# A change to a kernel

A Trainium2 kernel in Tile for eight cores. Each change is traced through the code before it is run; then its result is given, and at the end why.

## The inputs

From the reference program:

~~~python
D_MODEL = 1024
BATCH = 1
SEQ = 512
DEPTH = 2
GRID_W = 64
CTX_LEN = 256
N_MIXERS = 2
N_SSD_LAYERS = (DEPTH + 1) // 2
N_POOL_LAYERS = DEPTH // 2
EPS = 1e-6
SSD_D_INNER = 2 * D_MODEL
SSD_HEAD_DIM = 64
SSD_HEADS = SSD_D_INNER // SSD_HEAD_DIM
SSD_GROUPS = 8
SSD_HPG = SSD_HEADS // SSD_GROUPS
SSD_STATE = 128
SSD_CONV = 5
SSD_CHUNK = 128
SSD_BC_DIM = SSD_GROUPS * SSD_STATE
SSD_CONV_DIM = SSD_D_INNER + 2 * SSD_BC_DIM
SSD_IN_DIM = SSD_D_INNER + SSD_CONV_DIM + 2 * SSD_HEADS
POOL_WINDOWS = (2, 4, 8, 16)
POOL_GROUPS = len(POOL_WINDOWS)
POOL_GROUP_DIM = D_MODEL // POOL_GROUPS
PEER_HEADS = 8
PEER_NKEYS = 128
PEER_EXPERTS = PEER_NKEYS * PEER_NKEYS
PEER_DKEY = 256
PEER_HALF = PEER_DKEY // 2
PEER_TOPK = 16
PEER_BLOCK = 128
kernel_name = 'hybrid_ssd_pool_peer_dit'
~~~

The reference program's inputs, by name, type and shape, before any split over the cores:

~~~text
x: bfloat16 [1, 512, 1024]
c: bfloat16 [1, 1024]
ctx: bfloat16 [1, 256, 1024]
c_ctx: bfloat16 [1024]
mod_w: bfloat16 [2, 1024, 6144]
mod_b: bfloat16 [2, 6144]
norm_w: bfloat16 [2, 2, 1024]
ssd_in_w: bfloat16 [1, 1024, 6208]
ssd_conv_w: bfloat16 [1, 5, 4096]
ssd_conv_b: bfloat16 [1, 4096]
ssd_dt_bias: bfloat16 [1, 2, 32]
ssd_a_log: bfloat16 [1, 2, 32]
ssd_d: bfloat16 [1, 32]
ssd_norm_w: bfloat16 [1, 2048]
ssd_out_w: bfloat16 [1, 2048, 1024]
pool_w: bfloat16 [1, 4, 256, 256]
pool_scale: bfloat16 [1, 1024]
peer_q_w: bfloat16 [2, 1024, 2048]
peer_keys: bfloat16 [2, 8, 2, 128, 128]
peer_u: bfloat16 [2, 16384, 1024]
peer_v: bfloat16 [2, 16384, 1024]
final_norm_w: bfloat16 [1024]
~~~

## The kernel

This version passes the check below. Parts that the changes do not touch are left out, as marked.

~~~python
import numpy as np
import ml_dtypes
import concourse.bass as bass
from concourse import mybir
# ... lines 5 to 10 stand in the diff
RG = [list(range(8))]
EPS = 1e-6
ds = bass.ds
NPB = ml_dtypes.bfloat16
# ... lines 15 to 17 left out
def _consts():
    ident = np.eye(128, dtype=np.float32)
    iota = np.tile(np.arange(128, dtype=np.float32)[None], (128, 1))
    s = np.arange(128)[:, None]
# ... lines 22 to 40 stand in the diff
    for g, k in enumerate((2, 4, 8, 16)):
        lo = k // 2
        hi = k - 1 - lo
        def win(n):
            m = np.zeros((n, n), np.float32)
            for t in range(n):
                a, b = max(t - lo, 0), min(t + hi + 1, n)
                m[t, a:b] = 1.0 / (b - a)
            return m
        rw, cw = win(8), win(64)
# ... lines 51 to 57 stand in the diff
    if dbg is None:
# ... lines 59 to 66 stand in the diff
    x, ctx = ins["x"], ins["ctx"]
    cp = tc.sbuf_pool(name="const", bufs=1)
    wp = tc.sbuf_pool(name="wts", bufs=1)
    pp = tc.psum_pool(name="ps", bufs=1)
    with cp as cpool, wp as wpool, pp as psum:
        def mm_ps(shape=(128, 512), dt=F32, tag="mm", bufs=4):
            return psum.tile(list(shape), dt, name=tag, tag=tag, bufs=bufs)
        def tp_ps(shape, dt=BF):
# ... lines 75 to 131 stand in the diff
                    T.matmul(me_ps[:, c, :], lhsT=mw0[:, c, k, :], rhs=scb[:, :, k], start=(k == 0), stop=(k == 7))
            me = cpool.tile([128, 4], F32, name="me")
            V.tensor_tensor(out=me[:].rearrange("p (c v) -> p c v", v=2), in0=me_ps[:],
                            in1=vc[:, 48:50].unsqueeze(2).to_broadcast([128, 2, 2]), op=OP.add)
            with tc.collective(replica_groups=RG, shared_outs=[mallc[:]], sems=1) as cc:
# ... lines 137 to 150 stand in the diff
                (rv,) = cc.sems
                inc = cc.remote_dma_broadcast_einops(mall[:], ml_sb[:], remote_sem=rv, repeat="R p f -> S p R f")
                cc.wait_inc(rv, inc, acquire=[mall[:]])
        def mcol(l, c):
# ... lines 155 to 161 stand in the diff
        V.tensor_copy(xT[:], xo_ps[:])
        UT = wpool.tile([128, 8, 2048], BF, name="UT")
        KT = wpool.tile([128, 16, 128], BF, name="KT")
        W = {}
        def load_v(l):
            VW = wpool.tile([128, 16, 1024], BF, name="VW", tag="QV")
            W["V"] = VW
            vv = ins["peer_v"][l].rearrange("(e p) d -> p e d", p=128)
            for j in range(4):
                SY.dma_start(out=VW[:, j * 4:(j + 1) * 4, :], in_=vv[:, j * 4:(j + 1) * 4, :])
        def load_peer(l):
            kn = wpool.tile([128, 16, 128], BF, name="kn")
            SY.dma_start(out=kn[:], in_=ins["peer_keys"][l].rearrange("h k n c -> n (h k) c"))
            QW = wpool.tile([128, 8, 2048], BF, name="QW", tag="QV")
            W["Q"] = QW
            SY.dma_start(out=QW[:], in_=ins["peer_q_w"][l].rearrange("(k p) n -> p k n", p=128))
            for j in range(2):
                kp = tp_ps([128, 8, 128])
                for i in range(8):
                    T.transpose(kp[:, i, :], kn[:, j * 8 + i, :], identb)
                S.copy(KT[:, j * 8:(j + 1) * 8, :], kp[:])
            uv = ins["peer_u"][l].rearrange("(e p) d -> p e d", p=128)
            for e in range(16):
                un = wpool.tile([128, 1024], BF, name="un", bufs=3)
                SY.dma_start(out=un[:], in_=uv[:, e, :])
                up = tp_ps([128, 8, 128])
                for k in range(8):
                    T.transpose(up[:, k, :], un[:, k * 128:(k + 1) * 128], identb)
                if e % 2 == 0:
# ... lines 191 to 207 stand in the diff
                V.tensor_tensor(out=hx[:], in0=hx[:], in1=vc[:, 32:40].unsqueeze(2).to_broadcast([128, 8, 64]), op=OP.mult)
                hb = pool.tile([128, 8, 64], BF, name="hb")
                V.tensor_copy(hb[:], hx[:])
                return hb, hx
            gs = pool.tile([128, 8], F32, name="gs")
            V.scalar_tensor_tensor(out=gs[:], in0=mcol(l, scale_c), scalar=1.0, in1=nw(l, n), op0=OP.add, op1=OP.mult)
            V.tensor_tensor(out=hx[:], in0=hx[:], in1=gs[:].unsqueeze(2).to_broadcast([128, 8, 64]), op=OP.mult)
            hb = pool.tile([128, 8, 64], BF, name="hb")
            shb = mcol(l, shift_c).unsqueeze(2).to_broadcast([128, 8, 64])
            if want_f32:
                V.tensor_tensor(out=hx[:], in0=hx[:], in1=shb, op=OP.add)
                V.tensor_copy(hb[:], hx[:])
            else:
                V.tensor_tensor(out=hb[:], in0=hx[:], in1=shb, op=OP.add)
            return hb, hx
        with tc.sbuf_pool(name="ssd", bufs=1) as sp:
            hvf = sp.tile([8, 4], F32, name="hvf")
            cc_ = sp.tile([8, 768], F32, name="cc_")
            ub = sp.tile([8, 512], BF, name="ub")
# ... lines 227 to 229 left out
            cctx = sp.tile([128, 3, 256], BF, name="cctx")
            sz = sp.tile([128, 2, 512], BF, name="sz")
            with tc.sbuf_pool(name="ssdb", bufs=1) as sb:
# ... lines 233 to 262 stand in the diff
                    V.scalar_tensor_tensor(out=gsc[:], in0=mallc[:, :, 3], scalar=1.0, in1=nw(0, 0), op0=OP.add, op1=OP.mult)
# ... lines 264 to 275 stand in the diff
                        T.matmul(dp[0:8, 0:n], lhsT=iwdt[:, k].rearrange("p d h -> p (d h)"), rhs=hT[:, k, o:o + n],
                                 start=(k == 0), stop=(k == 7))
                    V.tensor_scalar(dtr[:, o:o + n], dp[0:8, 0:n], hvf[:, 0:1], None, OP.add)
                e1 = sb.tile([8, 768], F32, name="e1")
                S.activation(e1[:], dtr[:], AF.Abs)
                S.activation(e1[:], e1[:], AF.Exp, scale=-1.0)
                S.activation(e1[:], e1[:], AF.Ln, bias=1.0)
                dt = sb.tile([8, 768], F32, name="dt")
                V.scalar_tensor_tensor(out=dt[:], in0=dtr[:], scalar=0.0, in1=e1[:], op0=OP.max, op1=OP.add)
                ac = sb.tile([8, 1], F32, name="ac")
# ... lines 286 to 303 stand in the diff
                S.activation(w6[:], w6[:], AF.Exp)
                V.tensor_tensor(out=w6[:], in0=w6[:], in1=dt[:].rearrange("p (c l) -> p c l", l=128), op=OP.mult)
                u4 = sb.tile([8, 4, 128], F32, name="u4")
                V.tensor_tensor(out=u4[:], in0=tu[:, 0:4].unsqueeze(2).to_broadcast([8, 4, 128]), in1=c6[:, 0:4], op=OP.add)
                S.activation(ub[:], u4[:].rearrange("p c l -> p (c l)"), AF.Exp)
                et = sb.tile([8, 6], F32, name="et")
                S.activation(et[:], tot[:], AF.Exp)
# ... lines 311 to 317 stand in the diff
                T.matmul(eb_ps[:], lhsT=one8[:], rhs=etd[:].rearrange("p a b -> p (a b)"), start=True, stop=True)
                V.tensor_copy(etb[:].rearrange("p a b -> p (a b)"), eb_ps[:])
                dw_ps = sm_ps([128, 2, 6, 8])
                for c in range(6):
                    T.transpose(dw_ps[:, 0, c, :], dt[:, c * 128:(c + 1) * 128], identf[0:8, 0:8])
                    T.transpose(dw_ps[:, 1, c, :], w6[:, c, :], identf[0:8, 0:8])
                V.tensor_copy(dwt[:], dw_ps[:])
                dbg("dwt", dwt[:])
                diag = sb.tile([128, 20, 128], BF, name="diag")
                for i in range(20):
                    V.tensor_scalar(diag[:, i, :], identb, vc[:, 64 + i:65 + i], None, OP.mult)
                px = sb.tile([128, 4, 516], BF, name="px")
                pc = sb.tile([128, 3, 260], BF, name="pc")
                V.memset(px[:, :, 0:2], 0.0)
                V.memset(px[:, :, 514:516], 0.0)
                V.memset(pc[:, :, 0:2], 0.0)
                V.memset(pc[:, :, 258:260], 0.0)
                for m in range(4):
                    col = 256 + m * 128
                    p1 = mm_ps()
                    for k in range(8):
                        T.matmul(p1[:], lhsT=iw[:, k, col:col + 128], rhs=hT[:, k, 0:512], start=(k == 0), stop=(k == 7))
                    V.tensor_copy(px[:, m, 2:514], p1[:])
                    if m < 3:
                        p2 = mm_ps()
                        for k in range(8):
                            T.matmul(p2[:, 0:256], lhsT=iw[:, k, col:col + 128], rhs=hT[:, k, 512:768], start=(k == 0), stop=(k == 7))
# ... lines 345 to 356 stand in the diff
                    for k in range(8):
                        T.matmul(p1[:], lhsT=iw[:, k, m * 128:(m + 1) * 128], rhs=hT[:, k, 0:512], start=(k == 0), stop=(k == 7))
                    S.activation(sz[:, m, :], p1[:], AF.Silu)
# ... lines 360 to 365 stand in the diff
                for c in range(6):
                    src = cx[:, :, c * 128:(c + 1) * 128] if c < 4 else cctx[:, :, (c - 4) * 128:(c - 3) * 128]
                    tpx = tp_ps([128, 3, 128])
                    for m in range(3):
                        T.transpose(tpx[:, m, :], src[:, m, :], identb)
                    S.copy(bt[:, c, :], tpx[:, 2, :])
                    xin = tpx[:, 0:2, :].rearrange("p a b -> p (a b)").rearrange("p (h q) -> p h q", h=4)
                    for d in range(2):
                        if c < 4:
                            V.tensor_tensor(out=xd[:, c, d, :].rearrange("p (h q) -> p h q", h=4), in0=xin,
                                            in1=dwt[:, 0, c, d * 4:d * 4 + 4].unsqueeze(2).to_broadcast([128, 4, 64]), op=OP.mult)
                        V.tensor_tensor(out=xw[:, c, d, :].rearrange("p (h q) -> p h q", h=4), in0=xin,
                                        in1=dwt[:, 1, c, d * 4:d * 4 + 4].unsqueeze(2).to_broadcast([128, 4, 64]), op=OP.mult)
                sin = sd.tile([128, 2, 4, 256], BF, name="sin")
                for d in range(2):
                    order = [4, 5, 0, 1, 2, 3] if d == 0 else [5, 4, 3, 2, 1, 0]
                    st = sd.tile([128, 256], F32, name="st", bufs=2)
                    for i, c in enumerate(order):
# ... lines 384 to 387 left out
                        s_ps = mm_ps()
# ... lines 389 to 391 left out
                        else:
                            V.tensor_tensor(out=st[:].rearrange("p (h q) -> p h q", h=4), in0=st[:].rearrange("p (h q) -> p h q", h=4),
                                            in1=etb[:, d * 4:d * 4 + 4, c].unsqueeze(2).to_broadcast([128, 4, 64]), op=OP.mult)
                            V.tensor_tensor(out=st[:], in0=st[:], in1=s_ps[:, 0:256], op=OP.add)
                gt_ps = mm_ps()
                for c in range(4):
                    T.matmul(gt_ps[:, c * 128:(c + 1) * 128], lhsT=cx[:, 2, c * 128:(c + 1) * 128],
# ... lines 399 to 429 stand in the diff
                vsq = sd.tile([128, 2, 512], BF, name="vsq")
                ow = sd.tile([128, 2, 1024], BF, name="ow")
                SY.dma_start(out=ow[:], in_=ins["ssd_out_w"][0].rearrange("(a p) n -> p a n", p=128)[:, ds(pid * 2, 2), :])
                for j in range(2):
                    V.tensor_scalar(ow[:, j, :], ow[:, j, :], vc[:, 84 + j:85 + j], None, OP.mult)
                for j in range(2):
                    y_ps = mm_ps()
# ... lines 437 to 446 left out
                    yv = sd.tile([128, 512], F32, name="yv", bufs=2)
                    V.scalar_tensor_tensor(out=yv[:], in0=cx[:, j, :], scalar=dcol[:, j:j + 1], in1=y_ps[:], op0=OP.mult, op1=OP.add)
                    V.tensor_tensor(out=vb[:, j, :], in0=yv[:], in1=sz[:, j, :], op=OP.mult)
                    S.activation(vsq[:, j, :], vb[:, j, :], AF.Square)
                dbg("vb", vb[:])
                ys = sd.tile([128, 8, 9, 64], BF, name="ys")
                yr = sd.tile([128, 8, 9, 64], BF, name="yr")
                for n in range(9):
                    o_ps = mm_ps()
                    for j in range(2):
                        T.matmul(o_ps[:], lhsT=onesb if n == 8 else ow[:, j, n * 128:(n + 1) * 128],
# ... lines 458 to 468 left out
                    cc.wait_inc(rv, inc, acquire=[yr[:]])
                red = mm_ps()
                red2 = sm_ps([128, 64])
# ... lines 472 to 481 stand in the diff
                V.tensor_tensor(out=yo[:], in0=yo[:], in1=mcol(0, 2).unsqueeze(2).to_broadcast([128, 8, 64]), op=OP.mult)
# ... lines 483 to 488 stand in the diff
                dbg("hh%d" % l, hb[:])
                ha = sp.tile([128, 8, 8, 64], BF, name="ha")
                with tc.collective(replica_groups=RG, shared_outs=[ha[:]], sems=1) as cc:
                    (rv,) = cc.sems
                    inc = cc.remote_dma_broadcast_einops(ha[:].rearrange("p r k t -> p r (k t)"), hb[:].rearrange("p k t -> p (k t)"),
                                                         remote_sem=rv, repeat="R p f -> S p R f")
                    cc.wait_inc(rv, inc, acquire=[ha[:]])
                qT = sp.tile([128, 16, 64], BF, name="qT")
                for j in range(2):
                    qp = mm_ps()
# ... lines 499 to 506 left out
                for half in range(2):
                    sps = mm_ps()
                    for hq in range(4):
                        for hh in range(2):
                            s_ = (hh * 4 + hq) * 2 + half
                            T.matmul(sps[hh * 64:hh * 64 + 64, hq * 128:(hq + 1) * 128], lhsT=qT[:, s_, :], rhs=KT[:, s_, :],
# ... lines 513 to 518 stand in the diff
                    tmp = sp.tile([128, 128], F32, name="tmp", bufs=2)
                    V.max(out=tv[:, s_, 0:8], in_=sc_[:, s_, :])
                    V.max_index(out=ti[:, s_, 0:8], in_max=tv[:, s_, 0:8], in_values=sc_[:, s_, :])
# ... lines 522 to 527 left out
                V.tensor_tensor(out=cand[:], in0=tv[:, 0:4, :].unsqueeze(3).to_broadcast([128, 4, 16, 16]),
                                in1=tv[:, 4:8, :].unsqueeze(2).to_broadcast([128, 4, 16, 16]), op=OP.add)
                top = sp.tile([128, 4, 16], F32, name="top")
                pos = sp.tile([128, 4, 16], U32, name="pos")
                for q in range(4):
                    cq = cand[:, q].rearrange("p a b -> p (a b)")
                    tmp2 = sp.tile([128, 256], F32, name="tmp2", bufs=2)
# ... lines 535 to 541 left out
                V.tensor_tensor(out=ex[:], in0=top[:], in1=top[:, :, 0:1].to_broadcast([128, 4, 16]), op=OP.subtract)
                S.activation(ex[:], ex[:], AF.Exp)
                zz = sp.tile([128, 4], F32, name="zz")
                V.tensor_reduce(out=zz[:], in_=ex[:], axis=AX.X, op=OP.add)
                V.reciprocal(out=zz[:], in_=zz[:])
                V.tensor_tensor(out=pk[:, 2], in0=ex[:], in1=zz[:].unsqueeze(2).to_broadcast([128, 4, 16]), op=OP.mult)
# ... lines 548 to 553 left out
                for w in range(2):
                    E_ = V if w == 0 else G
                    eq = sp.tile([128, 64, 16], F32, name="eq%d" % w)
                    V.tensor_tensor(out=eq[:], in0=paf[:, w, :].unsqueeze(2).to_broadcast([128, 64, 16]),
                                     in1=iotab[:, 0:16].unsqueeze(1).to_broadcast([128, 64, 16]), op=OP.is_equal)
                    eq4 = eq[:].rearrange("p (q k) a -> p q k a", q=4)
                    E_.tensor_tensor(out=eq4, in0=eq4, in1=tif[:, w * 4:w * 4 + 4, :].unsqueeze(2).to_broadcast([128, 4, 16, 16]), op=OP.mult)
                    ii = sp.tile([128, 64], F32, name="ii%d" % w)
                    V.tensor_reduce(out=ii[:], in_=eq[:], axis=AX.X, op=OP.add)
                    V.tensor_copy(pk[:, w].rearrange("p a b -> p (a b)"), ii[:])
                tk_ps = sm_ps([128, 3, 64])
                for w in range(3):
# ... lines 566 to 587 stand in the diff
                    (rv,) = cc.sems
                    inc = cc.remote_dma_broadcast_einops(gr[:].rearrange("p r a t -> p r (a t)"),
                                                         gs[:].rearrange("p (s a) t -> p s (a t)", s=8),
# ... lines 591 to 602 stand in the diff
                ys = sp.tile([128, 8, 8, 64], BF, name="ysp", tag="b1")
                yr = sp.tile([128, 8, 8, 64], BF, name="yrp", tag="b2")
                for n in range(8):
                    yp = mm_ps()
                    for e in range(16):
                        T.matmul(yp[:], lhsT=W["V"][:, e, n * 128:(n + 1) * 128], rhs=ga[:, e, :], start=(e == 0), stop=(e == 15))
# ... lines 609 to 618 left out
                red = mm_ps()
                for R in range(8):
                    T.matmul(red[:], lhsT=identb, rhs=yr[:, R].rearrange("p n t -> p (n t)"), start=(R == 0), stop=(R == 7))
                dbg("p%d" % l, red[:])
                yo = sp.tile([128, 8, 64], F32, name="yop")
                V.tensor_tensor(out=yo[:], in0=red[:].rearrange("p (n t) -> p n t", n=8),
                                in1=mcol(l, 5).unsqueeze(2).to_broadcast([128, 8, 64]), op=OP.mult)
                V.tensor_tensor(out=xT[:], in0=xT[:], in1=yo[:], op=OP.add)
# ... lines 627 to 629 left out
        with tc.sbuf_pool(name="pool", bufs=1) as sp:
            ptw = sp.tile([64, 4, 8, 64], BF, name="ptw")
            S.dma_start(out=ptw[:].rearrange("p a b c -> p (a b c)"), in_=pt_d[ds(pid, 1), :, :].rearrange("o a b -> (o a) b"))
            pw = sp.tile([128, 4, 2, 256], BF, name="pw")
            S.dma_start(out=pw[:], in_=ins["pool_w"][0].rearrange("g (a p) d -> p g a d", p=128))
            hb, hx = rms_mod(1, 0, sp, 0, 1, want_f32=True)
            hp = tp_ps([64, 1024])
            for k in range(8):
                T.transpose(hp[:, k * 128:(k + 1) * 128], hb[:, k, :], identb)
            ho = sp.tile([64, 1024], BF, name="ho")
            V.tensor_copy(ho[:], hp[:])
            hall = sp.tile([64, 8, 1024], BF, name="hall")
            with tc.collective(replica_groups=RG, shared_outs=[hall[:]], sems=1) as cc:
                (rv,) = cc.sems
                inc = cc.remote_dma_broadcast_einops(hall[:], ho[:], remote_sem=rv, repeat="R p f -> S p R f")
                cc.wait_inc(rv, inc, acquire=[hall[:]])
            pps = mm_ps()
# ... lines 647 to 651 left out
            V.tensor_tensor(out=pT[:], in0=pps[:].rearrange("p (k t) -> p k t", k=8), in1=hx[:], op=OP.subtract)
# ... lines 653 to 666 left out
        with tc.sbuf_pool(name="fin", bufs=1) as sp:
# ... lines 668 to 674 left out
            with tc.collective(replica_groups=RG, shared_outs=[fa[:]], sems=1) as cc:
                (rv,) = cc.sems
                inc = cc.remote_dma_broadcast_einops(fa[:], fo[:], remote_sem=rv, repeat="R p f -> S p R f")
# ... lines 678 to 681 left out
~~~

## The check

Each version is built for the chip and then run in the instruction-level simulator with its race detector on. The run must end, and the outputs must be finite and agree with the reference within bounds. A version can fail by a data race, a semaphore race, a deadlock, NaN or inf, wrong values, a read of memory that it has not written, or a refusal by the build. The simulator fills memory that was never written with NaN and refuses most reads of bytes that still belong to an earlier tile. Tile gives a tile its slot at its first write; tiles of one tag take their slots in the order in which the code first writes them, while other ready work may be reordered; a deadlock over slots is found when the kernel is built. The race detector takes semaphore waits and drains, with what follows from them, as order. Queue order serves between TensorE's matmuls and transposes, except in the row-tile case below; on another engine it does not order a compute instruction's write after an earlier compute instruction's read, whatever the distance. It also counts as data races, when nothing orders them, two engines on one PSUM bank and 32-partition quadrant, reads included; two matmuls from different row tiles of one tiling mode into one bank and quadrant; and two Pool instructions in which different Q7 cores both read or both write the same 16 partitions, the cores being counted from each operand's start partition. A wait on an engine's compute instruction covers its earlier compute instructions. Most reads of SBUF or PSUM bytes last written under another tensor's name are refused, padding included.

## Change 1, to the kernel above

~~~diff
--- before.py
+++ after.py
@@ -5,6 +5,7 @@
 BF = mybir.dt.bfloat16
 F32 = mybir.dt.float32
 U32 = mybir.dt.uint32
+I32 = mybir.dt.int32
 AF = mybir.ActivationFunctionType
 OP = mybir.AluOpType
 AX = mybir.AxisListType
@@ -22,19 +23,24 @@
     l = np.arange(128)[None]
     mf = np.where(s <= l, 0.0, -1e30).astype(np.float32)
     mb = np.where(s >= l, 0.0, -1e30).astype(np.float32)
-    cb = np.concatenate([ident, iota, np.tile(mf, (1, 4)), np.tile(mb, (1, 4)), np.ones((128, 128), np.float32)], 1)
-    cf = np.zeros((128, 2048), np.float32)
+    sel = np.zeros((128, 8, 128), np.float32)
+    for r in range(8):
+        for b in (0, 32, 64):
+            sel[b + r, r, :] = 1.0
+    sel = sel.reshape(128, 1024)
+    sel4 = np.zeros((128, 256), np.float32)
+    for h in range(4):
+        sel4[h, h * 64:(h + 1) * 64] = 1.0
+    iot = np.tile(np.repeat(np.arange(128, dtype=np.float32), 16)[None], (128, 1))
+    cb = np.concatenate([ident, np.ones((128, 128), np.float32), iota], 1)
+    cb2 = np.concatenate([mf, mb, sel, -sel, sel4], 1)
+    cf = np.zeros((128, 144), np.float32)
     cf[:, 0:128] = ident
-    for r in range(8):
-        cf[r, 128 + r * 128:128 + (r + 1) * 128] = 1.0
-    for h in range(4):
-        cf[h, 1152 + h * 64:1152 + (h + 1) * 64] = 1.0
-    cf[0:4, 1408] = 1.0
-    cf[4:8, 1408] = -1.0
-    cf[4:8, 1409] = 1.0
-    cf[0:4, 1410] = 1.0
-    cf[4:8, 1411] = 1.0
-    cf[:, 1412] = -0.5
+    cf[0:4, 128] = 1.0
+    cf[4:8, 128] = -1.0
+    cf[4:8, 129] = 1.0
+    cf[0:4, 130] = 1.0
+    cf[4:8, 131] = 1.0
     rs = np.ones(768, np.float32)
     rs[::128] = 0.0
     pt = np.zeros((8, 64, 4, 8, 64), np.float32)
@@ -51,7 +57,7 @@
         for r in range(8):
             for R in range(8):
                 pt[r, :, g, R, :] = rw[r, R] * cw.T
-    return cb.astype(NPB), cf, rs, pt.reshape(8, 64, 2048).astype(NPB)
+    return cb.astype(NPB), cb2.astype(NPB), iot.astype(NPB), cf, rs, pt.reshape(8, 64, 2048).astype(NPB)
 def _body(tc, ins, outs, dbg=None):
     nc = tc.nc
     V, S, G, T, SY = nc.vector, nc.scalar, nc.gpsimd, nc.tensor, nc.sync
@@ -59,8 +65,10 @@
         def dbg(*a):
             pass
     pid = nc.partition_id()
-    cb_np, cf_np, rs_np, pt_np = _consts()
+    cb_np, cb2_np, iot_np, cf_np, rs_np, pt_np = _consts()
     cb_d = nc.inline_tensor(cb_np, name="k_cb")
+    cb2_d = nc.inline_tensor(cb2_np, name="k_cb2")
+    iot_d = nc.inline_tensor(iot_np, name="k_iot")
     cf_d = nc.inline_tensor(cf_np, name="k_cf")
     rs_d = nc.inline_tensor(np.tile(rs_np[None], (8, 1)), name="k_rs")
     pt_d = nc.inline_tensor(pt_np, name="k_pt")
@@ -75,57 +83,71 @@
             return psum.tile(list(shape), dt, name="tp", tag="tp", bufs=2)
         def sm_ps(shape, dt=F32):
             return psum.tile(list(shape), dt, name="sm", tag="sm", bufs=2)
-        cb = cpool.tile([128, 1408], BF, name="cb")
-        cf = cpool.tile([128, 2048], F32, name="cf")
+        cb = cpool.tile([128, 384], BF, name="cb")
+        cf = cpool.tile([128, 144], F32, name="cf")
+        identb = cb[:, 0:128]
+        onesb = cb[:, 128:256]
+        iotab = cb[:, 256:384]
+        identf = cf[:, 0:128]
         SY.dma_start(out=cb[:], in_=cb_d[:, :])
-        SY.dma_start(out=cf[:], in_=cf_d[:, :])
-        identb = cb[:, 0:128]
-        iotab = cb[:, 128:256]
-        maskf = cb[:, 256:768]
-        maskb = cb[:, 768:1280]
-        onesb = cb[:, 1280:1408]
-        identf = cf[:, 0:128]
         crow = cpool.tile([16, 128], BF, name="crow")
-        SY.dma_start(out=crow[0:8, :], in_=ins["c"][0, :].rearrange("(a p) -> a p", p=128))
-        SY.dma_start(out=crow[8:16, :], in_=ins["c_ctx"][:].rearrange("(a p) -> a p", p=128))
+        S.dma_start(out=crow[0:8, :], in_=ins["c"][0, :].rearrange("(a p) -> a p", p=128))
+        S.dma_start(out=crow[8:16, :], in_=ins["c_ctx"][:].rearrange("(a p) -> a p", p=128))
+        mwv = ins["mod_w"].rearrange("l (k p) (c j) -> p l k c j", p=128, c=6)
+        mw0 = cpool.tile([128, 2, 8, 128], BF, name="mw0")
+        S.dma_start(out=mw0[:, 0], in_=mwv[:, 0, :, 0, ds(pid * 128, 128)])
+        SY.dma_start(out=mw0[:, 1], in_=mwv[:, 0, :, 1, ds(pid * 128, 128)])
         vrow = cpool.tile([96, 128], BF, name="vrow")
-        SY.dma_start(out=vrow[0:32, :], in_=ins["norm_w"].rearrange("l n (a p) -> (l n a) p", p=128))
-        SY.dma_start(out=vrow[32:40, :], in_=ins["final_norm_w"].rearrange("(a p) -> a p", p=128))
-        SY.dma_start(out=vrow[40:48, :], in_=ins["pool_scale"].rearrange("o (a p) -> (o a) p", p=128))
-        SY.dma_start(out=vrow[48:60, :], in_=ins["mod_b"].rearrange("l (c j) -> (l c) j", c=6)[:, ds(pid * 128, 128)])
+        G.dma_start(out=vrow[48:60, :], in_=ins["mod_b"].rearrange("l (c j) -> (l c) j", c=6)[:, ds(pid * 128, 128)])
+        G.dma_start(out=vrow[0:32, :], in_=ins["norm_w"].rearrange("l n (a p) -> (l n a) p", p=128))
+        G.dma_start(out=vrow[32:40, :], in_=ins["final_norm_w"].rearrange("(a p) -> a p", p=128))
+        G.dma_start(out=vrow[40:48, :], in_=ins["pool_scale"].rearrange("o (a p) -> (o a) p", p=128))
         cbias = ins["ssd_conv_b"].rearrange("o (a p) -> (o a) p", p=128)
-        SY.dma_start(out=vrow[60:62, :], in_=cbias[ds(pid * 2, 2), :])
-        SY.dma_start(out=vrow[62:63, :], in_=cbias[ds(pid + 16, 1), :])
-        SY.dma_start(out=vrow[63:64, :], in_=cbias[ds(pid + 24, 1), :])
         cw = ins["ssd_conv_w"].rearrange("o k (a p) -> (o k) a p", p=128)
-        for k in range(5):
-            SY.dma_start(out=vrow[64 + 4 * k:66 + 4 * k, :], in_=cw[k, ds(pid * 2, 2), :])
-            SY.dma_start(out=vrow[66 + 4 * k:67 + 4 * k, :], in_=cw[k, ds(pid + 16, 1), :])
-            SY.dma_start(out=vrow[67 + 4 * k:68 + 4 * k, :], in_=cw[k, ds(pid + 24, 1), :])
-        SY.dma_start(out=vrow[84:86, :], in_=ins["ssd_norm_w"].rearrange("o (a p) -> (o a) p", p=128)[ds(pid * 2, 2), :])
+        offs = [pid * 2, pid * 2 + 1, pid + 16, pid + 24]
+        G.dma_start(out=vrow[60:62, :], in_=cbias[ds(pid * 2, 2), :])
+        for m in range(4):
+            if m >= 2:
+                G.dma_start(out=vrow[60 + m:61 + m, :], in_=cbias[ds(offs[m], 1), :])
+            G.dma_start(out=vrow[64 + 5 * m:69 + 5 * m, :], in_=cw[:, ds(offs[m], 1), :].rearrange("k a p -> (k a) p"))
+        G.dma_start(out=vrow[84:86, :], in_=ins["ssd_norm_w"].rearrange("o (a p) -> (o a) p", p=128)[ds(pid * 2, 2), :])
         hv = cpool.tile([8, 4], BF, name="hv")
         for d in range(2):
-            SY.dma_start(out=hv[4 * d:4 * d + 4, 0:1], in_=ins["ssd_dt_bias"][0, d, ds(pid * 4, 4)].unsqueeze(1))
-            SY.dma_start(out=hv[4 * d:4 * d + 4, 1:2], in_=ins["ssd_a_log"][0, d, ds(pid * 4, 4)].unsqueeze(1))
-            SY.dma_start(out=hv[4 * d:4 * d + 4, 2:3], in_=ins["ssd_d"][0, ds(pid * 4, 4)].unsqueeze(1))
+            G.dma_start(out=hv[4 * d:4 * d + 4, 0:1], in_=ins["ssd_dt_bias"][0, d, ds(pid * 4, 4)].unsqueeze(1))
+            G.dma_start(out=hv[4 * d:4 * d + 4, 1:2], in_=ins["ssd_a_log"][0, d, ds(pid * 4, 4)].unsqueeze(1))
+        G.dma_start(out=hv[0:4, 2:3], in_=ins["ssd_d"][0, ds(pid * 4, 4)].unsqueeze(1))
+        def rsqrt(pool, ap, scale, shape, tg):
+            m_ = pool.tile(shape, F32, name="rq_m" + tg)
+            y_ = pool.tile(shape, F32, name="rq_y" + tg)
+            t_ = pool.tile(shape, F32, name="rq_t" + tg)
+            V.tensor_scalar(m_[:], ap, scale, EPS, OP.mult, OP.add)
+            V.tensor_scalar(t_[:].bitcast(I32), m_[:].bitcast(I32), 1, None, OP.arith_shift_right)
+            V.tensor_scalar(y_[:].bitcast(I32), t_[:].bitcast(I32), -1.0, float(0x5F3759DF), OP.mult, OP.add)
+            for _ in range(3):
+                V.tensor_tensor(out=t_[:], in0=y_[:], in1=y_[:], op=OP.mult)
+                V.scalar_tensor_tensor(out=t_[:], in0=t_[:], scalar=-0.5, in1=m_[:], op0=OP.mult, op1=OP.mult)
+                V.scalar_tensor_tensor(out=y_[:], in0=t_[:], scalar=1.5, in1=y_[:], op0=OP.add, op1=OP.mult)
+            return y_
+        cb2 = cpool.tile([128, 2560], BF, name="cb2")
+        iot = cpool.tile([128, 128, 16], BF, name="iot")
+        rsm = cpool.tile([8, 768], F32, name="rsm")
+        mask2 = (cb2[:, 0:128], cb2[:, 128:256])
+        selw = cb2[:, 256:1280]
+        nsel = cb2[:, 1280:2304]
+        sel4 = cb2[:, 2304:2560]
         sc_t = tp_ps([128, 16])
         T.transpose(sc_t[:], crow[:], identb[0:16, 0:16])
         scb = cpool.tile([128, 2, 8], BF, name="scb")
         S.activation(scb[:].rearrange("p a b -> p (a b)"), sc_t[:], AF.Silu)
         vt = tp_ps([128, 96])
-        V.memset(vrow[64:96, :], 0.0) if False else None
         T.transpose(vt[:, 0:86], vrow[0:86, :], identb[0:86, 0:86])
         vc = cpool.tile([128, 86], F32, name="vc")
         V.tensor_copy(vc[:], vt[:, 0:86])
         def nw(l, n):
             return vc[:, (l * 2 + n) * 8:(l * 2 + n) * 8 + 8]
-        mwv = ins["mod_w"].rearrange("l (k p) (c j) -> p l k c j", p=128, c=6)
         mall = cpool.tile([128, 8, 12], F32, name="mall")
         mallc = cpool.tile([128, 8, 4], F32, name="mallc")
-        with tc.sbuf_pool(name="modp", bufs=1) as mp:
-            mw0 = mp.tile([128, 2, 8, 128], BF, name="mw0")
-            for c in range(2):
-                S.dma_start(out=mw0[:, c], in_=mwv[:, 0, :, c, ds(pid * 128, 128)])
+        if True:
             me_ps = sm_ps([128, 2, 2])
             for c in range(2):
                 for k in range(8):
@@ -137,14 +159,16 @@
                 (rv,) = cc.sems
                 inc = cc.remote_dma_broadcast_einops(mallc[:], me[:], remote_sem=rv, repeat="R p f -> S p R f")
                 cc.wait_inc(rv, inc, acquire=[mallc[:]])
+        def mod_rest():
+            mwt = wpool.tile([128, 10, 8, 128], BF, name="mwt", tag="QV")
+            for j in range(2, 12):
+                l, c = divmod(j, 6)
+                SY.dma_start(out=mwt[:, j - 2], in_=mwv[:, l, :, c, ds(pid * 128, 128)])
             m2_ps = sm_ps([128, 12])
             ml_sb = cpool.tile([128, 12], F32, name="ml_sb")
             for j in range(2, 12):
-                l, c = divmod(j, 6)
-                mwt = mp.tile([128, 8, 128], BF, name="mwt", bufs=3)
-                S.dma_start(out=mwt[:], in_=mwv[:, l, :, c, ds(pid * 128, 128)])
                 for k in range(8):
-                    T.matmul(m2_ps[:, j:j + 1], lhsT=mwt[:, k, :], rhs=scb[:, 0, k:k + 1], start=(k == 0), stop=(k == 7))
+                    T.matmul(m2_ps[:, j:j + 1], lhsT=mwt[:, j - 2, k, :], rhs=scb[:, 0, k:k + 1], start=(k == 0), stop=(k == 7))
             V.memset(ml_sb[:, 0:2], 0.0)
             V.tensor_tensor(out=ml_sb[:, 2:12], in0=m2_ps[:, 2:12], in1=vc[:, 50:60], op=OP.add)
             with tc.collective(replica_groups=RG, shared_outs=[mall[:]], sems=1) as cc:
@@ -155,7 +179,7 @@
             return mall[:, :, l * 6 + c]
         xT = cpool.tile([128, 8, 64], F32, name="xT")
         xo = cpool.tile([64, 1024], BF, name="xo")
-        SY.dma_start(out=xo[:], in_=x[0, ds(pid * 64, 64), :])
+        G.dma_start(out=xo[:], in_=x[0, ds(pid * 64, 64), :])
         xo_ps = tp_ps([128, 8, 64])
         for k in range(8):
             T.transpose(xo_ps[:, k, :], xo[:, k * 128:(k + 1) * 128], identb[0:64, 0:64])
@@ -191,17 +215,13 @@
                     S.copy(UT[:, :, e * 128:(e + 1) * 128], up[:])
                 else:
                     V.tensor_copy(UT[:, :, e * 128:(e + 1) * 128], up[:])
-        mhalf = cf[:, 1412:1413]
         def rms_mod(l, n, pool, shift_c, scale_c, want_f32=False, name="h"):
             sq = pool.tile([128, 8, 64], BF, name="sq")
             S.activation(sq[:], xT[:], AF.Square)
             ss = sm_ps([128, 64])
             for k in range(8):
                 T.matmul(ss[:], lhsT=onesb, rhs=sq[:, k, :], start=(k == 0), stop=(k == 7))
-            r0 = pool.tile([128, 64], F32, name="r0")
-            V.tensor_scalar(r0[:], ss[:], 1.0 / 1024, EPS, OP.mult, OP.add)
-            rstd = pool.tile([128, 64], F32, name="rstd")
-            G.tensor_tensor(out=rstd[:], in0=r0[:], in1=mhalf.to_broadcast([128, 64]), op=OP.pow)
+            rstd = rsqrt(pool, ss[:], 1.0 / 1024, [128, 64], "a")
             hx = pool.tile([128, 8, 64], F32, name="hx")
             V.tensor_tensor(out=hx[:], in0=xT[:], in1=rstd[:].unsqueeze(1).to_broadcast([128, 8, 64]), op=OP.mult)
             if n is None:
@@ -233,30 +253,36 @@
                 iw = sb.tile([128, 8, 768], BF, name="iw")
                 iwd = sb.tile([128, 8, 64], BF, name="iwd")
                 wv = ins["ssd_in_w"][0].rearrange("(k p) n -> p k n", p=128)
-                SY.dma_start(out=iwd[:], in_=wv[:, :, 6144:6208])
-                SY.dma_start(out=iw[:, :, 256:512], in_=wv[:, :, ds(pid * 256 + 2048, 256)])
-                SY.dma_start(out=iw[:, :, 512:640], in_=wv[:, :, ds(pid * 128 + 4096, 128)])
-                SY.dma_start(out=iw[:, :, 640:768], in_=wv[:, :, ds(pid * 128 + 5120, 128)])
-                SY.dma_start(out=iw[:, :, 0:256], in_=wv[:, :, ds(pid * 256, 256)])
-                iwdt = sb.tile([128, 8, 2, 4], BF, name="iwdt")
-                V.tensor_copy(iwdt[:], iwd[:].rearrange("p k (d h) -> p k d h", d=2)[:, :, :, ds(pid * 4, 4)])
                 hT = sb.tile([128, 8, 768], BF, name="hT")
                 with tc.sbuf_pool(name="ssda", bufs=1) as sa:
-                    xn = []
+                    xin = sa.tile([128, 6, 1024], BF, name="xin")
+                    xv = x[0].rearrange("(a p) n -> p a n", p=128)
+                    SY.dma_start(out=xin[:, 0:2], in_=xv[:, 0:2])
+                    S.dma_start(out=xin[:, 2:4], in_=xv[:, 2:4])
+                    SY.dma_start(out=xin[:, 4:6], in_=ctx[0].rearrange("(a p) n -> p a n", p=128))
+                    S.dma_start(out=iwd[:], in_=wv[:, :, 6144:6208])
+                    SY.dma_start(out=cf[:], in_=cf_d[:, :])
+                    SY.dma_start(out=iw[:, :, 512:640], in_=wv[:, :, ds(pid * 128 + 4096, 128)])
+                    SY.dma_start(out=iw[:, :, 640:768], in_=wv[:, :, ds(pid * 128 + 5120, 128)])
+                    SY.dma_start(out=iw[:, :, 256:512], in_=wv[:, :, ds(pid * 256 + 2048, 256)])
+                    SY.dma_start(out=iw[:, :, 0:256], in_=wv[:, :, ds(pid * 256, 256)])
+                    SY.dma_start(out=cb2[:], in_=cb2_d[:, :])
+                    SY.dma_start(out=rsm[:], in_=rs_d[:, :])
+                    iwdt = sb.tile([128, 8, 2, 4], BF, name="iwdt")
+                    V.tensor_copy(iwdt[:], iwd[:].rearrange("p k (d h) -> p k d h", d=2)[:, :, :, ds(pid * 4, 4)])
+                    ssq = sb.tile([128, 6], F32, name="ssq")
+                    xn = sa.tile([128, 6, 1024], BF, name="xn")
                     for t in range(6):
-                        xt = sa.tile([128, 1024], BF, name="xt", bufs=6)
-                        src = x[0, t * 128:(t + 1) * 128, :] if t < 4 else ctx[0, (t - 4) * 128:(t - 3) * 128, :]
-                        S.dma_start(out=xt[:], in_=src)
                         sqd = sa.tile([128, 1024], BF, name="sqd", bufs=2)
-                        ssq = sb.tile([128, 1], F32, name="ssq", bufs=6)
-                        S.activation(sqd[:], xt[:], AF.Square, accum_out=ssq[:])
-                        r0 = sb.tile([128, 1], F32, name="r0s", bufs=6)
-                        V.tensor_scalar(r0[:], ssq[:], 1.0 / 1024, EPS, OP.mult, OP.add)
-                        rs = sb.tile([128, 1], F32, name="rss", bufs=6)
-                        G.tensor_tensor(out=rs[:], in0=r0[:], in1=mhalf, op=OP.pow)
-                        xnt = sa.tile([128, 1024], BF, name="xnt", bufs=6)
-                        V.tensor_scalar(xnt[:], xt[:], rs[:], None, OP.mult)
-                        xn.append(xnt)
+                        if t % 2 == 0:
+                            S.activation(sqd[:], xin[:, t], AF.Square, accum_out=ssq[:, t:t + 1])
+                        else:
+                            V.scalar_tensor_tensor(out=sqd[:], in0=xin[:, t], scalar=1.0, in1=xin[:, t],
+                                                   op0=OP.mult, op1=OP.mult, accum_out=ssq[:, t:t + 1])
+                    for (a, b) in ((0, 4), (4, 6)):
+                        rsx = rsqrt(sb, ssq[:, a:b], 1.0 / 1024, [128, b - a], "x%d" % a)
+                        for t in range(a, b):
+                            V.tensor_scalar(xn[:, t], xin[:, t], rsx[:, t - a:t - a + 1], None, OP.mult)
                     gsx = sb.tile([128, 8], F32, name="gsx")
                     V.scalar_tensor_tensor(out=gsx[:], in0=mallc[:, :, 2], scalar=1.0, in1=nw(0, 0), op0=OP.add, op1=OP.mult)
                     gsc = sb.tile([128, 8], F32, name="gsc")
@@ -264,12 +290,16 @@
                     for k in range(8):
                         hp = tp_ps([128, 768])
                         for t in range(6):
-                            T.transpose(hp[:, t * 128:(t + 1) * 128], xn[t][:, k * 128:(k + 1) * 128], identb)
-                        V.tensor_scalar(hT[:, k, 0:512], hp[:, 0:512], gsx[:, k:k + 1], mallc[:, k, 0:1], OP.mult, OP.add)
-                        S.activation(hT[:, k, 512:768], hp[:, 512:768], AF.Identity, bias=mallc[:, k, 1:2], scale=gsc[:, k:k + 1])
+                            T.transpose(hp[:, t * 128:(t + 1) * 128], xn[:, t, k * 128:(k + 1) * 128], identb)
+                        if k % 2:
+                            V.tensor_scalar(hT[:, k, 0:512], hp[:, 0:512], gsx[:, k:k + 1], mallc[:, k, 0:1], OP.mult, OP.add)
+                            S.activation(hT[:, k, 512:768], hp[:, 512:768], AF.Identity, bias=mallc[:, k, 1:2], scale=gsc[:, k:k + 1])
+                        else:
+                            S.activation(hT[:, k, 0:512], hp[:, 0:512], AF.Identity, bias=mallc[:, k, 0:1], scale=gsx[:, k:k + 1])
+                            V.tensor_scalar(hT[:, k, 512:768], hp[:, 512:768], gsc[:, k:k + 1], mallc[:, k, 1:2], OP.mult, OP.add)
                 dbg("hT", hT[:])
                 dtr = sb.tile([8, 768], F32, name="dtr")
-                V.tensor_copy(hvf[:, 0:3], hv[:, 0:3])
+                V.tensor_copy(hvf[:, 0:2], hv[:, 0:2])
                 for (o, n) in ((0, 512), (512, 256)):
                     dp = mm_ps()
                     for k in range(8):
@@ -286,18 +316,16 @@
                 S.activation(ac[:], hvf[:, 1:2], AF.Exp)
                 av = sb.tile([8, 768], F32, name="av")
                 V.tensor_scalar(av[:], dt[:], ac[:], -1.0, OP.mult, OP.mult)
-                rsm = sb.tile([8, 768], F32, name="rsm")
-                SY.dma_start(out=rsm[:], in_=rs_d[:, :])
                 cs = sb.tile([8, 768], F32, name="cs")
                 V.tensor_tensor_scan(out=cs[:], data0=rsm[:], data1=av[:], initial=0.0, op0=OP.mult, op1=OP.add)
                 tot = sb.tile([8, 6], F32, name="tot")
                 V.tensor_copy(tot[:], cs[:].rearrange("p (c l) -> p c l", l=128)[:, :, 127])
-                V.tensor_scalar(av[:], av[:], cf[0:8, 1409:1410], None, OP.mult)
-                V.scalar_tensor_tensor(out=cc_[:], in0=cs[:], scalar=cf[0:8, 1408:1409], in1=av[:], op0=OP.mult, op1=OP.add)
+                V.tensor_scalar(av[:], av[:], cf[0:8, 129:130], None, OP.mult)
+                V.scalar_tensor_tensor(out=cc_[:], in0=cs[:], scalar=cf[0:8, 128:129], in1=av[:], op0=OP.mult, op1=OP.add)
                 tw = sb.tile([8, 6], F32, name="tw")
                 tu = sb.tile([8, 6], F32, name="tu")
-                V.tensor_scalar(tw[:], tot[:], cf[0:8, 1410:1411], None, OP.mult)
-                V.tensor_scalar(tu[:], tot[:], cf[0:8, 1411:1412], None, OP.mult)
+                V.tensor_scalar(tw[:], tot[:], cf[0:8, 130:131], None, OP.mult)
+                V.tensor_scalar(tu[:], tot[:], cf[0:8, 131:132], None, OP.mult)
                 w6 = sb.tile([8, 6, 128], F32, name="w6")
                 c6 = cc_[:].rearrange("p (c l) -> p c l", l=128)
                 V.tensor_tensor(out=w6[:], in0=tw[:].unsqueeze(2).to_broadcast([8, 6, 128]), in1=c6, op=OP.subtract)
@@ -311,7 +339,6 @@
                 etd = sb.tile([8, 8, 6], F32, name="etd")
                 V.tensor_tensor(out=etd[:], in0=et[:].unsqueeze(1).to_broadcast([8, 8, 6]),
                                 in1=identf[0:8, 0:8].unsqueeze(2).to_broadcast([8, 8, 6]), op=OP.mult)
-                onesf = cf[0:8, 128:1152]
                 one8 = sb.tile([8, 128], F32, name="one8")
                 V.memset(one8[:], 1.0)
                 eb_ps = sm_ps([128, 48])
@@ -345,12 +372,12 @@
                         S.copy(pc[:, m, 2:258], p2[:, 0:256])
                     p3 = mm_ps()
                     for k in range(5):
-                        T.matmul(p3[:], lhsT=diag[:, k * 4 + m, :], rhs=px[:, m, k:k + 512], start=(k == 0), stop=(k == 4))
+                        T.matmul(p3[:], lhsT=diag[:, m * 5 + k, :], rhs=px[:, m, k:k + 512], start=(k == 0), stop=(k == 4))
                     S.activation(cx[:, m, :], p3[:], AF.Silu, bias=vc[:, 60 + m:61 + m])
                     if m < 3:
                         p4 = mm_ps()
                         for k in range(5):
-                            T.matmul(p4[:, 0:256], lhsT=diag[:, k * 4 + m, :], rhs=pc[:, m, k:k + 256], start=(k == 0), stop=(k == 4))
+                            T.matmul(p4[:, 0:256], lhsT=diag[:, m * 5 + k, :], rhs=pc[:, m, k:k + 256], start=(k == 0), stop=(k == 4))
                         S.activation(cctx[:, m, :], p4[:, 0:256], AF.Silu, bias=vc[:, 60 + m:61 + m])
                 for m in range(2):
                     p1 = mm_ps()
@@ -360,6 +387,7 @@
                 dbg("cx", cx[:])
                 dbg("sz", sz[:])
             with tc.sbuf_pool(name="ssdd", bufs=1, reuse_waits="tile") as sd:
+                mod_rest()
                 xd = sd.tile([128, 4, 2, 256], BF, name="xd")
                 xw = sd.tile([128, 6, 2, 256], BF, name="xw")
                 bt = sd.tile([128, 6, 128], BF, name="bt")
@@ -399,31 +427,36 @@
                              rhs=cx[:, 3, c * 128:(c + 1) * 128], start=True, stop=True)
                 gt = sd.tile([128, 512], BF, name="gt")
                 S.copy(gt[:], gt_ps[:])
-                nsel = sd.tile([8, 1024], F32, name="nsel")
-                V.tensor_scalar(nsel[:], onesf, -1.0, None, OP.mult)
-                selb = sd.tile([8, 1024], BF, name="selb")
-                V.tensor_copy(selb[:], onesf)
+                csp = sd.tile([72, 512], BF, name="csp")
+                rem = sd.tile([8, 512], F32, name="rem", bufs=2)
+                G.memset(csp[:], 0.0)
+                V.tensor_copy(csp[0:8, :], cc_[:, 0:512])
+                V.tensor_tensor(out=rem[:], in0=cc_[:, 0:512], in1=csp[0:8, :], op=OP.subtract)
+                V.tensor_copy(csp[32:40, :], rem[:])
+                rem2 = sd.tile([8, 512], F32, name="rem", bufs=2)
+                hi2 = sd.tile([8, 512], BF, name="hi2")
+                V.tensor_copy(hi2[:], rem[:])
+                V.tensor_tensor(out=rem2[:], in0=rem[:], in1=hi2[:], op=OP.subtract)
+                V.tensor_copy(csp[64:72, :], rem2[:])
                 mt = sd.tile([128, 8, 512], BF, name="mt")
                 cu = sd.tile([128, 8, 512], BF, name="cu")
                 for r in range(8):
                     d_ps = mm_ps()
                     for c in range(4):
                         o = d_ps[:, c * 128:(c + 1) * 128]
-                        cl = cc_[:, c * 128:(c + 1) * 128]
-                        T.matmul(o, lhsT=onesf[:, r * 128:(r + 1) * 128], rhs=cl, start=True, stop=False)
-                        T.matmul(o, lhsT=cl, rhs=nsel[:, r * 128:(r + 1) * 128], start=False, stop=False)
-                        T.matmul(o, lhsT=identb, rhs=(maskf if r < 4 else maskb)[:, 0:128], start=False, stop=True)
+                        cl = csp[:, c * 128:(c + 1) * 128]
+                        T.matmul(o, lhsT=selw[0:72, r * 128:(r + 1) * 128], rhs=cl, start=True, stop=False)
+                        T.matmul(o, lhsT=cl, rhs=nsel[0:72, r * 128:(r + 1) * 128], start=False, stop=False)
+                        T.matmul(o, lhsT=identb, rhs=mask2[r // 4], start=False, stop=True)
                     ee = sd.tile([128, 512], BF, name="ee", bufs=2)
                     S.activation(ee[:], d_ps[:], AF.Exp)
                     V.tensor_tensor(out=mt[:, r, :], in0=ee[:], in1=gt[:], op=OP.mult)
                     u_ps = mm_ps()
-                    T.matmul(u_ps[:], lhsT=selb[:, r * 128:(r + 1) * 128], rhs=ub[:], start=True, stop=True)
+                    T.matmul(u_ps[:], lhsT=selw[0:8, r * 128:(r + 1) * 128], rhs=ub[:], start=True, stop=True)
                     V.tensor_tensor(out=cu[:, r, :], in0=u_ps[:], in1=cx[:, 3, :], op=OP.mult)
                 dcol_ps = sm_ps([128, 2])
-                sel4 = sd.tile([4, 256], BF, name="sel4")
-                V.tensor_copy(sel4[:], cf[0:4, 1152:1408])
                 for j in range(2):
-                    T.matmul(dcol_ps[:, j:j + 1], lhsT=sel4[:, j * 128:(j + 1) * 128], rhs=hv[0:4, 2:3], start=True, stop=True)
+                    T.matmul(dcol_ps[:, j:j + 1], lhsT=sel4[0:4, j * 128:(j + 1) * 128], rhs=hv[0:4, 2:3], start=True, stop=True)
                 dcol = sd.tile([128, 2], F32, name="dcol")
                 V.tensor_copy(dcol[:], dcol_ps[:])
                 vb = sd.tile([128, 2, 512], BF, name="vb")
@@ -472,10 +505,7 @@
                 for R in range(8):
                     T.matmul(red[:], lhsT=identb, rhs=yr[:, R, 0:8, :].rearrange("p n t -> p (n t)"), start=(R == 0), stop=(R == 7))
                     T.matmul(red2[:], lhsT=identb, rhs=yr[:, R, 8, :], start=(R == 0), stop=(R == 7))
-                r0 = sd.tile([128, 64], F32, name="r0y")
-                V.tensor_scalar(r0[:], red2[:], 1.0 / 2048, EPS, OP.mult, OP.add)
-                rs = sd.tile([128, 64], F32, name="rsy")
-                G.tensor_tensor(out=rs[:], in0=r0[:], in1=mhalf.to_broadcast([128, 64]), op=OP.pow)
+                rs = rsqrt(sd, red2[:], 1.0 / 2048, [128, 64], "y")
                 yo = sd.tile([128, 8, 64], F32, name="yo")
                 V.tensor_tensor(out=yo[:], in0=red[:].rearrange("p (n t) -> p n t", n=8),
                                 in1=rs[:].unsqueeze(1).to_broadcast([128, 8, 64]), op=OP.mult)
@@ -483,6 +513,7 @@
                 V.tensor_tensor(out=xT[:], in0=xT[:], in1=yo[:], op=OP.add)
                 dbg("xa0", xT[:])
         load_peer(0)
+        SY.dma_start(out=iot[:].rearrange("p a b -> p (a b)"), in_=iot_d[:, :])
         def peer(l):
             with tc.sbuf_pool(name="peer%d" % l, bufs=1) as sp:
                 hb, hx = rms_mod(l, 1, sp, 3, 4)
@@ -513,6 +544,12 @@
                                      start=True, stop=True)
                     S.copy(sc_[:, half * 4:(half + 1) * 4, :].rearrange("p a b -> p (a b)"), sps[:])
                 dbg("s%d" % l, sc_[:])
+                ga = sp.tile([128, 16, 512], BF, name="ga")
+                for e in range(16):
+                    ap_ = mm_ps()
+                    for k in range(8):
+                        T.matmul(ap_[:], lhsT=UT[:, k, e * 128:(e + 1) * 128], rhs=ha[:, :, k, :], start=(k == 0), stop=(k == 7))
+                    S.activation(ga[:, e, :], ap_[:], AF.Gelu_apprx_tanh)
                 tv = sp.tile([128, 8, 16], F32, name="tv")
                 ti = sp.tile([128, 8, 16], U32, name="ti")
                 for s_ in range(8):
@@ -566,22 +603,22 @@
                     for hh in range(2):
                         T.matmul(tk_ps[hh * 64:hh * 64 + 64, w, :], lhsT=pk[:, w].rearrange("p a b -> p (a b)"),
                                  rhs=identb[:, hh * 64:hh * 64 + 64], start=True, stop=True)
-                tk = sp.tile([128, 3, 64], F32, name="tk")
+                tk = sp.tile([128, 3, 64], BF, name="tk")
                 V.tensor_copy(tk[:], tk_ps[:])
                 dbg("tk%d" % l, tk[:])
                 gs = sp.tile([128, 128, 64], BF, name="gs_", tag="b1")
                 gr = sp.tile([128, 8, 16, 64], BF, name="gr_", tag="b2")
                 for tb in range(4):
-                    o1 = sp.tile([128, 16, 128], BF, name="o1", bufs=2)
-                    o2 = sp.tile([128, 16, 128], BF, name="o2", bufs=2)
-                    for i in range(16):
-                        t = tb * 16 + i
-                        V.tensor_scalar(o1[:, i, :], iotab, tk[:, 0, t:t + 1], tk[:, 2, t:t + 1], OP.is_equal, OP.mult)
-                        V.tensor_scalar(o2[:, i, :], iotab, tk[:, 1, t:t + 1], None, OP.is_equal)
+                    o1 = sp.tile([128, 128, 16], BF, name="o1", bufs=2)
+                    o2 = sp.tile([128, 128, 16], BF, name="o2", bufs=2)
+                    tkc = lambda w: tk[:, w, tb * 16:(tb + 1) * 16].unsqueeze(1).to_broadcast([128, 128, 16])
+                    V.tensor_tensor(out=o2[:], in0=iot[:], in1=tkc(1), op=OP.is_equal)
+                    V.tensor_tensor(out=o1[:], in0=iot[:], in1=tkc(0), op=OP.is_equal)
+                    V.tensor_tensor(out=o1[:], in0=o1[:], in1=tkc(2), op=OP.mult)
                     for i4 in range(4):
                         gp = mm_ps()
                         for i in range(4):
-                            T.matmul(gp[:, i * 128:(i + 1) * 128], lhsT=o2[:, i4 * 4 + i, :], rhs=o1[:, i4 * 4 + i, :], start=True, stop=True)
+                            T.matmul(gp[:, i * 128:(i + 1) * 128], lhsT=o2[:, :, i4 * 4 + i], rhs=o1[:, :, i4 * 4 + i], start=True, stop=True)
                         t0 = tb * 16 + i4 * 4
                         S.copy(gs[:, :, t0:t0 + 4], gp[:].rearrange("p (t i) -> p i t", t=4))
                 with tc.collective(replica_groups=RG, shared_outs=[gr[:]], sems=1) as cc:
@@ -591,12 +628,6 @@
                                                          remote_sem=rv, rearrange="R P S F -> S P R F")
                     cc.wait_inc(rv, inc, acquire=[gr[:]])
                 dbg("gr%d" % l, gr[:])
-                ga = sp.tile([128, 16, 512], BF, name="ga")
-                for e in range(16):
-                    ap_ = mm_ps()
-                    for k in range(8):
-                        T.matmul(ap_[:], lhsT=UT[:, k, e * 128:(e + 1) * 128], rhs=ha[:, :, k, :], start=(k == 0), stop=(k == 7))
-                    S.activation(ga[:, e, :], ap_[:], AF.Gelu_apprx_tanh)
                 for e in range(16):
                     g3 = ga[:, e, :].rearrange("p (r t) -> p r t", r=8)
                     V.tensor_tensor(out=g3, in0=g3, in1=gr[:, :, e, :], op=OP.mult)
~~~

### Trace

1. The diff, hunk by hunk.
- `I32` is added.
- `_consts` is repacked: cb [128,384], new cb2 [128,2560], new iot [128,2048], cf cut to [128,144].
- Header: cb/cf slices move, `mw0` goes to the const pool, parameter loads go to G, conv rows are regrouped as `64 + 5 * m`, and `rsqrt`, `cb2`, `iot` and `rsm` appear.
- The late modulation work becomes `mod_rest()`, with `mwt` under tag "QV".
- `rms_mod`, the input norm and the ssd norm take `rsqrt` in place of the Pool `pow`.
- Input stage: one `xin`, one `xn`, alternating V and S. cf, cb2 and rsm are loaded there.
- Scan: cf columns 128 to 131. Conv: `diag` index `m * 5 + k`.
- Decay: `csp` [72,512] replaces fp32 `cc_` in the matmuls; `nsel`/`selb`/`sel4` become slices of cb2.
- Peer: `ga` moves earlier, `tk` becomes BF, `o1`/`o2` become [128,128,16].

2. Constant slices. cb is ident 0:128, ones 128:256, iota 256:384, matching `identb`, `onesb`, `iotab`. cb2 is 128+128+1024+1024+256 = 2560, and the slices 0, 128, 256, 1280, 2304 agree. cf columns 128 (sign), 129 (rows 4-7), 130 (rows 0-3), 131 (rows 4-7) replace 1408 to 1411 one for one. The printed uses of `mhalf`, `onesf`, `maskf` and `maskb` are all replaced.

3. Is any row of `vrow[0:86]` unwritten before its transpose? Written rows: 0:32, 32:40, 40:48, 48:60, 60:62, then 62 and 63 from `if m >= 2`. For m=0 rows 64:69, m=1 69:74, m=2 74:79, m=3 79:84, then 84:86. All 86 are covered. `diag[:, i]` uses column 64+i, so tap k of block m sits at i = 5m+k, which is what `diag[:, m * 5 + k, :]` reads (last: 19). The offsets 2pid, 2pid+1, pid+16, pid+24 match the old ones. The rearrange `"k a p -> (k a) p"` folds an a of length 1, so its address is k times the row stride, a single step. The builder's treatment of that view is not printed.

4. `hv` column 2 now has only rows 0:4. Does anything read rows 4:8? `V.tensor_copy(hvf[:, 0:2], hv[:, 0:2])` was narrowed with it, and the other printed read is `rhs=hv[0:4, 2:3]`. Closed.

5. cf is now loaded in the input stage. An earlier reader would meet unwritten bytes. The transposes before it use `identb`; `identf` first appears with `etd` and the dwt transposes, after `SY.dma_start(out=cf[:], ...)`. cb2 is first read at `mask2`/`selw`, rsm at the scan and iot in `peer`, all after their loads. Tile makes the semaphores.

6. `rsqrt`. For m near 1, bits 0x3F800000 shifted right by one give 532676608. The next line forms 1597463007 - 532676608 in fp32. The Trainium skill says integer operands are converted and exact only below 2^24, so rounding of up to about a hundred units occurs. In a seed that is a relative error near 1e-5, below the seed's own few per cent. Then t = y², t = -0.5·t·m, y = (t+1.5)·y: the Newton step, three times, converging to fp32 level. The shift has the raw-bit form and its result is positive. The tiles are fp32 and int32 views of the same tile, so names agree. Tags differ ("a", "x0", "x4", "y"); `x0` has width 4 and `x4` width 2.

7. Input norm. xin holds x rows in t = 0..3 and ctx rows in t = 4, 5. S fills ssq columns 0, 2, 4 and V fills 1, 3, 5; `rsqrt` reads 0:4 and 4:6 after all six. The V accumulator is fp32, with `out` = x·x; the accumulator's reduction operation is not shown by name, and summation is the reading that fits. For hT, even k has S doing x with gsx and mallc 0 and V doing ctx with gsc and mallc 1; odd k swaps the engines and keeps the operands. V and S both read one `hp` bank (768·2 = 1536 B). Can they collide? Tile serialises two engines on a bank within a tensor, so the pair is ordered.

8. `mod_rest`. mwt is 10·8·128·2 = 20480 B in the "QV" slot whose largest tile is 32768 B. First writes run mwt, QW, then VW. The ten matmul groups release mwt and need nothing from QW, so no cycle of slots forms. j=2 uses slab 0 and j=11 slab 9. Columns of m2_ps accumulate one after another, each group finished before the next starts. The first printed `mcol` reader is `mcol(0, 2)` after the yr reduction; the input stage uses mallc. mall is written before that.

9. `csp`. Would the gaps, rows 8:32 and 40:64, feed NaN into K=72? `G.memset(csp[:], 0.0)` covers all 72 rows first, and V's writes start at 0, 32, 64. Values: row r is hi = bf16(c), row 32+r is bf16(c-hi), row 64+r is bf16(rem-hi2). `hi2` equals row 32+r, so the three pieces carry c to about 24 bits. The two `rem` tiles have `bufs=2`, so rem stays live while rem2 is written. The two-input V instructions all start in quadrant 0.

10. Decay matmuls. `selw[0:72, r*128...]` has ones in rows r, 32+r, 64+r, giving c[r,l]; `lhsT=cl` against nsel gives -c[r,s]; the identity adds the mask. r=0..3 uses mask2[0], r=4..7 mask2[1]. The first carries start, the last stop; each of the four column ranges completes before the next. K=72 needs three quadrants, so it starts in the same full-height tile as K=128, and queue order serves. u_ps uses rows 0:8 only, where only b=0 rows lie: one row, r. Its bank is another tile. dcol uses sel4 rows 0:4 in bf16 with bf16 hv.

11. Peer. `iot[p,n,t] = n`; tkc broadcasts 16 tokens over n. o1 = (n == tk0)·tk2, o2 = (n == tk1). Token i4·4+i is read as `o2[:, :, i4*4+i]`, step 16 elements, within one partition; for tb=3, i4=3, i=3 it is token 63. bf16 is exact for indices up to 127, and `tk_ps` is an identity product of pk through `identb`, so the weight is a bf16 value already. `ga` needs ha and UT only, both written earlier.

12. Space. The wts pool is 32768+4096+32768+4096+6144 = 79872 B. The const pool comes to 23360 B, with cb2 5120, iot 4096, mw0 4096, rsm 3072, xT and xo 4096, cb and cf 1344, the rest small: 6720 B more than before. The input stage reaches about 202000 B with ssda's 28672. In peer the printed tiles come to: ga, b1, b2 and o1/o2 at 16384 each = 65536; ha 8192, eq 8192, sc_ 4096, cand 4096 = 24576; hx, qT, tmp2, yop 8192; the rest about 8000 or more with index tiles from left-out lines. Sum near 106000 to 107500, total near 209000 to 210700. The Trainium skill gives about 208 KiB usable, 212992 B. The total lies within 5 KiB of the limit but below it; left-out tiles prevent an exact figure.

13. Weighing. No ordering, value or unwritten-read fault was found. Riskiest new access: the K=72 read of csp, closed by `G.memset(csp[:], 0.0)`. The residual risks are the peer pool's space, the V accumulator form and the `(k a)` view, all resting on builder details. The forecast is that the version passes.

Verdict before the run: it passes the check (chance of passing: 77 in 100).

### Result

The version passed the check.

## Why change 1 passed

A near version read memory that it had not written, or went out of bounds:

~~~text
concourse.bass_interp.WorkerFailure: Worker process crashed during simulation: 1 (exit code 1), 2 (exit code 1), 3 (exit code 1), 4 (exit code 1), 5 (exit code 1), 6 (exit code 1), 7 (exit code 1), 8 (exit code 1)
Worker 1 raised RuntimeError: Attempt to read data for sbuf tensor hv_132 (id: 11) accessed memory that's partially uninitialized
(The other workers' errors are in this exception's `raised`, and on stderr.)
~~~

From that version to this one:

~~~diff
--- before.py
+++ after.py
@@ -300,5 +300,5 @@
                 dbg("hT", hT[:])
                 dtr = sb.tile([8, 768], F32, name="dtr")
-                V.tensor_copy(hvf[:, 0:3], hv[:, 0:3])
+                V.tensor_copy(hvf[:, 0:2], hv[:, 0:2])
                 for (o, n) in ((0, 512), (512, 256)):
                     dp = mm_ps()
~~~

The edit that the near version puts to the test is the one to `hv`. In the kernel before the change, the load of `ssd_d` stood inside `for d in range(2)`, so it filled column 2 in rows 0:4 and again in rows 4:8. After the change, a single `G.dma_start(out=hv[0:4, 2:3], ...)` fills rows 0:4, and rows 4:8 of column 2 are never written. The DMAs for columns 0 and 1 still cover all eight rows.

`V.tensor_copy(hvf[:, 0:2], hv[:, 0:2])` keeps the read inside the written bytes. The near version copied `hv[:, 0:3]`, which takes in the four unwritten elements. Its message names `hv_132` as "partially uninitialized". It does not name the instruction, but this copy is the only line that differs and the version with the narrow copy passes, so it is the reader.

The narrowing costs nothing in the printed code. `hvf` is read at columns 0:1 and 1:2, and the third column is used straight from `hv` by `rhs=hv[0:4, 2:3]`, inside the four rows loaded. In the earlier passing kernel the wide copy was protected by the second load into rows 4:8.

The deciding rule is the check's: a `tensor_copy` that reads memory never written fails. The message confirms it.

On a chip. No chip run of this version is shown, and a pass in the simulator leaves that open.

The trace in hindsight. The forecast was right. Step 4 decided it: it found that only rows 0:4 of column 2 are loaded and that the copy "was narrowed with it". It did not check that no line reads `hvf` column 2; the printed lines read columns 0 and 1 only. Step 13 ranked the `csp` read as the riskiest, where the fault shown in the near version lies at `hv`. Recounted: 86 rows of `vrow`, 79872 B for wts, 23360 B for const, 28672 B for ssda, 20480 B for `mwt`. Step 7 guessed the accumulator's reduction, step 11 inferred that `pk` is bf16, and step 12 rested partly on left-out tiles. The pass settles for this check the fit in space, the `(k a)` view and the accumulator form.

To carry over. When a change drops loads into part of a tile, compare each remaining read's rows and columns with what is still written, whole-tile copies above all.
